# A change to a kernel

A Trainium2 kernel in Tile. Each change is traced through the code before it is run; then its result is given, and at the end why.

## The inputs

From the reference program:

~~~python
D_MODEL = 1024
BATCH = 1
SEQ = 256
DEPTH = 1
ATT_HEADS = 8
ATT_HEAD_DIM = 128
ATT_WIDTH = ATT_HEADS * ATT_HEAD_DIM
MOBA_BLOCK = 256
MOBA_TOPK = 3
Q_CHUNK = 128
ROPE_THETA = 500000.0
ROPE_DIM = ATT_HEAD_DIM // 4
GDN_HEADS = 8
GDN_KDIM = 128
GDN_VDIM = 128
GDN_KWIDTH = GDN_HEADS * GDN_KDIM
GDN_VWIDTH = GDN_HEADS * GDN_VDIM
CONV_WIDTH = 4
GDN_CHUNK = 64
EPS = 1e-6
NEG = -1e30
IN_SPLITS = [ATT_WIDTH, ATT_WIDTH, ATT_WIDTH, ATT_WIDTH,
             GDN_KWIDTH, GDN_KWIDTH, GDN_VWIDTH, GDN_VWIDTH,
             GDN_HEADS, GDN_HEADS,
             D_MODEL, D_MODEL]
IN_COLS = int(sum(IN_SPLITS))
IN_OFFSETS = [int(o) for o in np.cumsum(IN_SPLITS)[:-1]]
PLE_DIM = 256
MLA_HEADS = 8
MLA_NOPE_DIM = 64
MLA_ROPE_DIM = 32
MLA_V_DIM = 64
Q_LORA_RANK = 384
KV_LORA_RANK = 256
SB_HEADS = 8
SB_HEAD_DIM = 64
MLA_WIDTH = MLA_HEADS * MLA_V_DIM
SB_WIDTH = SB_HEADS * SB_HEAD_DIM
MIX_WIDTH = MLA_WIDTH + SB_WIDTH
ROPE_THETA_2 = 10000.0
Q_BLOCK = 128
def setup_inputs(seed=0):
    out = dict(first_inputs(seed))
    for name, value in second_inputs(seed + 1).items():
        if name != "x":
            out[name + "_2"] = value
    return out
def setup_inputs(seed=0):
    import zlib
    import numpy as np
    out = dict(_drawn_inputs(seed))
    spreads = {}
    factors = {'b_router_2': 2.797, 'b_gu_2': 8.0, 'b_dn_2': 8.0, 'g_ple_2': 22.497}
    for name, (base, spread) in spreads.items():
        noise = np.random.default_rng([zlib.crc32(name.encode()), seed]).standard_normal(out[name].shape)
        drawn = base * np.exp(spread * noise) if base else spread * noise
        out[name] = __import__('jax').numpy.asarray(drawn.astype(out[name].dtype))
    for name, factor in factors.items():
        out[name] = (out[name] * factor).astype(out[name].dtype)
    return out
~~~

## The kernel

This version passes the check below. Parts that the changes do not touch are left out, as marked.

~~~python
from contextlib import ExitStack
import concourse.bass as bass
import concourse.tile as tile
from concourse import mybir
from concourse._compat import with_exitstack
F32 = mybir.dt.float32
F32R = mybir.dt.float32r
I32 = mybir.dt.int32
U32 = mybir.dt.uint32
AF = mybir.ActivationFunctionType
ALU = mybir.AluOpType
AX = mybir.AxisListType
P = 128
S = 256
D = 1024
# ... lines 16 to 18 left out
B = 16
# ... lines 20 to 47 left out
    off, at = {}, 0
# ... lines 49 to 55 left out
def tile_net(ctx: ExitStack, tc: tile.TileContext, a: dict, dbg=None):
    nc = tc.nc
    V, A, G, T, SY = nc.vector, nc.scalar, nc.gpsimd, nc.tensor, nc.sync
    dbg = dbg or {}
    cst = ctx.enter_context(tc.tile_pool(name="cst", bufs=1))
    st = ctx.enter_context(tc.tile_pool(name="st", bufs=1))
    sm = ctx.enter_context(tc.tile_pool(name="sm", bufs=4))
    hres = cst.tile([P, 2, D], F32, name="hres")
# ... lines 64 to 73 left out
    gmo = cst.tile([P, D], F32, name="gmo")
# ... lines 75 to 77 left out
    RAW, HL = 3, 2
    raws = [(st, "raw", RAW)]
    parts = [(st, HL)]
    count = [0, 0]
    def slots():
        return sum(n_ for _, _, n_ in raws)
    def load(src, kc, n, pool=None, rows="(k p) n -> p k n"):
        if pool is None:
            i = count[0] % slots()
            count[0] += 1
            for pool, name, nb in raws:
# ... lines 89 to 91 left out
        else:
            (pool, nb), name = pool, "raw"
        raw = pool.tile([P, 2048], F32, name=name, bufs=nb)
        SY.dma_start(raw[:, :kc * n].rearrange("p (k n) -> p k n", k=kc), src.rearrange(rows, p=P))
        return raw
    def piece(src, kc, n, raw=None, by=None):
        if raw is None:
            raw = load(src, kc, n)
        i = count[1] % sum(n_ for _, n_ in parts)
        count[1] += 1
        pool, nb = parts[0] if i < parts[0][1] else parts[1]
        hi = pool.tile([P, 2048], F32R, name="whi", bufs=nb)
        lo = pool.tile([P, 2048], F32R, name="wlo", bufs=nb)
        m = kc * n
        split(hi[:, :m], lo[:, :m], raw[:, :m], by)
        v = lambda t: t[:, :m].rearrange("p (k n) -> p k n", k=kc)
        return v(hi), v(lo)
# ... lines 109 to 115 stand in the diff
            if i < wide:
                hi, lo = r_ if isinstance(r_, tuple) else piece(None, 4, 512, r_)
                pcs.append([(hi[:, k], lo[:, k]) for k in range(4)])
            else:
                pcs.append([])
                for q in range(2):
                    h_ = w.tile([P, 2, 512], F32R, name="w4")
                    l_ = w.tile([P, 2, 512], F32R, name="w4")
                    split(h_, l_, r_[:, q * 1024:(q + 1) * 1024].rearrange("p (k n) -> p k n", k=2))
                    pcs[-1] += [(h_[:, k], l_[:, k]) for k in range(2)]
# ... lines 126 to 138 stand in the diff
        for k0 in range(0, nk, step):
            kc = min(step, nk - k0)
            hi, lo = piece(w[k0 * P:(k0 + kc) * P], kc, n, raw and raw[k0 // step])
            for t in range(2):
                ts = slice(t * P, (t + 1) * P)
                for k in range(kc):
                    first, last = k0 + k == 0, k0 + k == nk - 1
                    T.matmul(ps[t][:, :n], xh[:, k0 + k, ts], hi[:, k], start=first, stop=False)
                    T.matmul(ps[t][:, :n], xh[:, k0 + k, ts], lo[:, k], start=False, stop=False)
                    T.matmul(ps[t][:, :n], xl[:, k0 + k, ts], hi[:, k], start=False, stop=last)
                    yield 3 * n / 2400.0
        for t in range(2):
            evac(t, ps[t][:, :n])
        yield 0.0
    def proj_tok_first(pp, w, xh, xl, n, evac, between, raw=(None, None)):
        step = 2048 // n
        pcs = [piece(w[k0 * P:min(k0 + step, 8) * P], min(step, 8 - k0), n, raw[k0 // step]) for k0 in (0, step)]
        for t in range(2):
            ts = slice(t * P, (t + 1) * P)
            ps = pp.tile([P, 512], F32, name="pm")
            for k in range(8):
                hi, lo = (x_[:, k % step] for x_ in pcs[k // step])
                T.matmul(ps[:, :n], xh[:, k, ts], hi, start=k == 0, stop=False)
                T.matmul(ps[:, :n], xh[:, k, ts], lo, start=False, stop=False)
                T.matmul(ps[:, :n], xl[:, k, ts], hi, start=False, stop=k == 7)
            evac(t, ps[:, :n])
            if t == 0:
                between()
    def proj_T_g(pp, w, xh, xl, nk, evac, raw=None):
        ps = [pp.tile([P, 512], F32, name="pm") for _ in range(2)]
        for k0 in range(0, nk, 4):
            hi, lo = piece(w[k0 * P:(k0 + 4) * P], 4, 512, raw and raw[k0 // 4])
            for b in range(2):
                for j in range(2):
                    ns = slice((2 * b + j) * P, (2 * b + j + 1) * P)
                    o = ps[b][:, j * 256:(j + 1) * 256]
                    for k in range(4):
                        first = k0 + k == 0 and j == 0
                        last = k0 + k == nk - 1 and j == 1
                        T.matmul(o, hi[:, k, ns], xh[:, k0 + k], start=first, stop=False)
                        T.matmul(o, hi[:, k, ns], xl[:, k0 + k], start=False, stop=False)
                        T.matmul(o, lo[:, k, ns], xh[:, k0 + k], start=False, stop=last)
                    yield 1.3
        for b in range(2):
            evac(b, ps[b].rearrange("p (j t) -> p j t", j=2))
# ... lines 184 to 191 left out
    def together(fill, gens, per=2.5):
        gens = list(gens)
        while True:
# ... lines 195 to 201 left out
            while fill is not None and (t < per or not gens):
                r = next(fill, None)
                if r is None:
# ... lines 205 to 209 left out
            if fill is None and not gens:
# ... lines 211 to 214 left out
        def tile(self, shape, dt, name):
            return self.pool.tile(shape, dt, name=name, bufs=self.bufs[name])
    class Pair:
        def __init__(self, w):
            self.t = [w.tile([P, 4, S], F32R, name="w4") for _ in range(2)]
        def __getitem__(self, key):
            _, c, sl = key if len(key) == 3 else (*key, slice(None))
            return self.t[c // 4][:, c % 4, sl]
        def part(self, c0, n, sl=slice(None)):
            assert c0 // 4 == (c0 + n - 1) // 4
            return self.t[c0 // 4][:, c0 % 4:c0 % 4 + n, sl]
    class Room:
        def __init__(self):
            t = st.tile([P, 2048], F32R, name="raw", bufs=RAW)
# ... lines 229 to 231 left out
        def part(self, c0, n, sl=slice(None)):
# ... lines 233 to 238 left out
    def rsqrt(ss, n, scale, eps, name):
        t = sm.tile([P, 16], F32, name="rs_t")
        r = sm.tile([P, 16], F32, name=name)
        V.tensor_scalar(t[:, :n], ss, scale, eps, ALU.mult, ALU.add)
        G.tensor_tensor(r[:, :n], t[:, :n], cc("nhalf")[:, :n], ALU.pow)
# ... lines 244 to 251 left out
    def split(hi, lo, src, by=None):
        A.copy(hi, src)
        (by or V).tensor_tensor(lo, src, hi.bitcast(F32), ALU.subtract)
# ... lines 255 to 264 left out
    def norm_T(wk, pm, x, gname, xh, xl, tiles=(0, 1)):
        us = {}
        for t in tiles:
            ss = sm.tile([P, 1], F32, name="n_ss")
            u = us[t] = wk.tile([P, D], F32, name="w4")
            A.activation(u, x[:, t], AF.Square, accum_out=ss)
            r = rsqrt(ss, 1, 1.0 / D, EPS, "n_r")
            V.tensor_scalar(u, x[:, t], r[:, :1], None, ALU.mult)
        for t in tiles:
            for b in range(2):
                ps = pm.tile([P, 4, P], F32, name="pm")
# ... lines 276 to 279 left out
                ts = slice(t * P, (t + 1) * P)
                split(xh.part(4 * b, 4, ts), xl.part(4 * b, 4, ts), uT)
    def softmax_T(wk, pm, heads, qT, kT, scale, normalise, res, wp=None):
        rsum = sm.tile([P, 2, 4], F32, name="sf_r")
        p1 = (wp or wk).tile([P, 4, 256], F32, name="w4")
        p0 = (wp or wk).tile([P, 4, 256], F32, name="w4")
        for t in range(2):
# ... lines 287 to 289 left out
            ssum = sm.tile([P, 4], F32, name="sf_s")
            mx = sm.tile([P, 4], F32, name="sf_m")
            for b in range(t + 1):
                ps = pm.tile([P, per, kn], F32, name="pm")
# ... lines 294 to 298 left out
            V.tensor_reduce(mx, pr[:, :, :kn], AX.X, ALU.max)
            V.tensor_scalar(mx, mx, -scale, None, ALU.mult)
            for j in range(4):
                A.activation(pr[:, j, :kn], pr[:, j, :kn], AF.Exp, bias=mx[:, j:j + 1], scale=scale,
                             accum_out=ssum[:, j:j + 1])
# ... lines 304 to 310 left out
            ps = pm.tile([P, 4, P], F32, name="pm")
# ... lines 312 to 324 left out
    keep = Pool(ctx.enter_context(tc.tile_pool(name="keep", bufs=1)), w4=4)
    ORDER = "01kstvo"
    cp = ctx.enter_context(ExitStack())
    pp = cp.enter_context(tc.tile_pool(name="pp", bufs=4, space=bass.MemoryType.PSUM))
    with ExitStack() as c1:
        both = ctx.enter_context(tc.tile_pool(name="both", bufs=1))
        pm = c1.enter_context(tc.tile_pool(name="ps", bufs=4, space=bass.MemoryType.PSUM))
        c2 = c1.enter_context(ExitStack())
        wk = c2.enter_context(tc.tile_pool(name="wk", bufs=1))
# ... lines 334 to 336 left out
        ps = pm.tile([P, P], F32, name="pm")
        transpose(ps[:, :16], v0)
        V.tensor_copy(vT[:, :16], ps[:, :16])
        xh = Pair(w)
        xl = Pair(w)
        norm_T(w, pm, x, "pre_norm_w", xh, xl)
# ... lines 343 to 346 left out
        first = [load(w_in[k0 * P:(k0 + 4) * P, 4096:4608], 4, 512) for k0 in (0, 4)]
# ... lines 348 to 350 left out
        at = 0
# ... lines 352 to 357 left out
        ps = pm.tile([P, P], F32, name="pm")
# ... lines 359 to 366 left out
        def angles():
            posi = sm.tile([P, 2], I32, name="posi", bufs=1)
            SY.dma_start(posi, a["positions_2"].rearrange("o (t p) -> p (o t)", p=P))
            posf = sm.tile([P, 2], F32, name="posf", bufs=1)
            V.tensor_copy(posf, posi)
            ang = sm.tile([P, 2, 16], F32, name="ang", bufs=1)
            kk = sm.tile([P, 2, 16], F32, name="angk", bufs=1)
# ... lines 374 to 403 left out
        def decays():
            hi, lo = piece(w_in[:, 8192:8208], 8, 16)
            ps = pp.tile([16, 256], F32, name="pm")
            for k in range(8):
                T.matmul(ps, hi[:, k], xh[:, k], start=k == 0, stop=False)
                T.matmul(ps, hi[:, k], xl[:, k], start=False, stop=False)
                T.matmul(ps, lo[:, k], xh[:, k], start=False, stop=k == 7)
# ... lines 411 to 414 left out
            ps = pm.tile([P, 2, 16], F32, name="pm")
# ... lines 416 to 421 left out
            ea = sm.tile([P, 8], F32, name="ea")
            A.activation(ea, alog, AF.Exp)
            sp = sm.tile([P, 2, 8], F32, name="sp")
# ... lines 425 to 430 left out
            ps = pm.tile([P, 4, 8], F32, name="pm")
# ... lines 432 to 434 left out
            Gc = sm.tile([P, 8], F32, name="Gc")
# ... lines 436 to 441 left out
        def conv_half(hh, res):
            for i in range(3):
                cv = w.tile([P, 4, S], F32, name="w4")
                def ev(b, ps, i=i, cv=cv):
                    xpad = wk.tile([P, 2, 260], F32, name="xpad", bufs=2)
                    V.memset(xpad[:, :, 0:3], 0.0)
                    A.copy(xpad[:, :, 3:259], ps)
                    for j in range(2):
                        ct = i * 8 + hh * 4 + 2 * b + j
                        o = cv[:, 2 * b + j]
                        V.tensor_scalar(o, xpad[:, j, 3:259], vec("conv_w", 72 + ct), None, ALU.mult)
                        for tap in (2, 1, 0):
                            V.scalar_tensor_tensor(o, xpad[:, j, tap:tap + 256], vec("conv_w", tap * 24 + ct), o,
                                                   ALU.mult, ALU.add)
                    o = cv[:, 2 * b:2 * b + 2]
                    th = w.tile([P, 2, S], F32, name="w2")
                    A.activation(th, o, AF.Tanh, scale=0.5)
                    V.scalar_tensor_tensor(o, th, 1.0, o, ALU.add, ALU.mult)
                base = 4096 + i * 1024 + hh * 512
                yield from proj_T_g(pp, w_in[:, base:base + 512], xh, xl, 8, ev, first if hh == i == 0 else None)
# ... lines 462 to 479 left out
        def inverse(X, out):
            V.tensor_copy(out, cc("eyes")[:64].rearrange("p (r c) -> p r c", r=B))
            tmp = w.tile([P, B, B], F32, name="w1")[:64]
            for j in range(B - 1):
                n, m = B - 1 - j, j + 1
                o = out[:, m:, :m]
                V.tensor_tensor(tmp[:, :n, :m], bc(X[:, j, m:], m), bm(out[:, j, :m], n), ALU.mult)
                V.tensor_tensor(o, o, tmp[:, :n, :m], ALU.subtract)
        def four(f):
            ps = pm.tile([P, 4, P], F32, name="pm")
# ... lines 490 to 494 left out
        def gdn_half(hh, cq, ck, cv):
            hs = slice(hh * 4, hh * 4 + 4)
# ... lines 497 to 501 left out
            for t in range(2):
                ts = slice(t * P, (t + 1) * P)
# ... lines 504 to 512 left out
                for nm, src, sc in (("q", cq, P ** -0.5), ("k", ck, None)):
                    dst = tk[nm] = w.tile([P, 4, P], F32, name="w2")
                    ps = four(lambda j, o: transpose(o, src[:, j, ts]))
                    sq = w.tile([P, 4, P], F32, name="w2")
                    A.activation(sq, ps, AF.Square)
                    ss = sm.tile([P, 4], F32, name="l_ss")
                    V.tensor_reduce(ss, sq, AX.X, ALU.add)
# ... lines 520 to 525 left out
                V.tensor_tensor(kb, tk["k"], bc(bet[:, t, hs], P), ALU.mult)
                if t == 0:
                    V.tensor_tensor(kdec, tk["k"], bc(kdf[:, hs], P), ALU.mult)
                ps = four(lambda j, o: transpose(o, cv[:, j, ts]))
                V.tensor_tensor(vb[:, t], ps, bc(hbet[:, t, hs], P), ALU.mult)
                yield 0.0
                for src, dst in ((tk["k"], KT[:, :, ts]), (kb, KQ[t][:, :, 0]), (tk["q"], KQ[t][:, :, 1])):
# ... lines 533 to 536 left out
                for b in range(2):
                    ps = pm.tile([P, 2, 2, P], F32, name="pm")
                    for j in range(2):
                        T.matmul(ps[:, j], KT[:, 2 * b + j, ts], KQ[t][:, 2 * b + j], start=True, stop=True)
# ... lines 541 to 546 left out
            X = w.tile([P, B, B], F32, name="w1")[:64]
            SY.dma_start(X, blocks_of(whole))
            yield 0.0
            Y = w.tile([P, B, B], F32, name="w1")[:64]
            inverse(X, Y)
# ... lines 552 to 565 left out
            for li, s in enumerate(LEVELS):
                ev = [Ts[t].rearrange("p h (b o s) -> p h b o s", o=2, s=s)[:, :, :, 0] for t in range(2)]
                ys, pss = [], []
                for t in range(2):
                    ps = pm.tile([P, 4, 64], F32, name="pm")
                    for j in range(4):
                        T.matmul(ps[:, j], MT[t][:, j], ev[t][:, j], start=True, stop=True)
# ... lines 573 to 578 left out
                        ps = pm.tile([P, 4, 64], F32, name="pm")
# ... lines 580 to 583 left out
                for t in range(2):
                    ps = pm.tile([P, 4, 64], F32, name="pm")
                    for j in range(4):
                        T.matmul(ps[:, j], TT[t][:, j], ys[t][:, j], start=True, stop=True)
                    V.tensor_tensor(ev[t], ev[t], ps.rearrange("p h (b s) -> p h b s", s=s), ALU.subtract)
# ... lines 589 to 615 left out
            V.tensor_tensor(o[:, 1], ps, bc(expG[:, 1, hs], P), ALU.mult)
# ... lines 617 to 634 left out
        def attn_proj(hh, tok):
            for i, nm in enumerate("qkv"):
                z = w.tile([P, 2, 4, P], F32, name="w4")
                def ev(t, ps, z=z, nm=nm):
                    p3 = ps.rearrange("p (h d) -> p h d", h=4)
                    A.copy(z[:, t], p3)
                    if nm != "v":
                        rope(w, z[:, t, :, 0:32], p3[:, :, 0:32], cc("cosa")[:, t * 32:t * 32 + 32],
                             cc("sina")[:, t * 32:t * 32 + 32], 4)
# ... lines 644 to 646 left out
        def attn_half(hh, tok):
# ... lines 648 to 657 left out
            PT, _ = res[0]
# ... lines 659 to 664 left out
            ps = pm.tile([P, 4, P], F32, name="pm")
# ... lines 666 to 670 left out
        def z_half(base, hh, res):
            sz = w.tile([P, 4, S], F32, name="w4")
            def ev(b, ps):
                th = w.tile([P, 2, S], F32, name="w2")
                A.activation(th, ps, AF.Tanh, scale=0.5)
                V.scalar_tensor_tensor(sz[:, 2 * b:2 * b + 2], th, 1.0, ps, ALU.add, ALU.mult)
            yield from proj_T_g(pp, w_in[:, base + hh * 512:base + hh * 512 + 512], xh, xl, 8, ev)
            res.append(sz)
        def gate_half(br, hh, res):
            gt = w.tile([P, 4, S], F32, name="w4")
            def ev(b, ps):
                A.activation(gt[:, 2 * b:2 * b + 2], ps, AF.Tanh, scale=0.5)
# ... lines 683 to 690 left out
            ps = pm.tile([P, 2, 2, P], F32, name="pm")
# ... lines 692 to 724 left out
        for br, (sz, wn) in enumerate(((sza, "w_branch_a"), (szb, "w_branch_b"))):
# ... lines 726 to 729 left out
            for hh in range(2):
                def ev(b, ps, br=br, hh=hh):
                    g = gates[br * 2 + hh][:, 2 * b:2 * b + 2]
                    m = mg[hh][:, 2 * b:2 * b + 2]
                    if br == 0:
                        V.scalar_tensor_tensor(m, g, 1.0, ps, ALU.add, ALU.mult)
                    else:
                        V.scalar_tensor_tensor(g, g, 1.0, ps, ALU.add, ALU.mult)
                        V.tensor_tensor(m, m, g, ALU.add)
# ... lines 739 to 748 left out
        ssq = sm.tile([P, 2, 2], F32, name="po_ss")
        def ev(t, nh, ps):
            o = oo[t][:, nh * 512:nh * 512 + 512]
            A.copy(o, ps)
            j = w.tile([P, 512], F32, name="w2")
            A.activation(j, ps, AF.Square, accum_out=ssq[:, t, nh:nh + 1])
            if nh == 0:
                return
            s1 = sm.tile([P, 1], F32, name="po_s1")
            V.tensor_tensor(s1, ssq[:, t, 0:1], ssq[:, t, 1:2], ALU.add)
            r = rsqrt(s1, 1, 1.0 / D, EPS, "n_r")
            V.scalar_tensor_tensor(oo[t], oo[t], r[:, :1], pnw, ALU.mult, ALU.mult)
            V.tensor_tensor(hres[:, t], hres[:, t], oo[t], ALU.add)
            if t == 0:
                norm_T(w, pm, hres, "g_attn_2", xh, xl, (0,))
        xh = Pair(keep)
        xl = Pair(keep)
# ... lines 766 to 783 left out
        def latent(src, n, c0_, gname):
            for t in range(2):
                ts = slice(t * P, (t + 1) * P)
# ... lines 787 to 796 left out
                ps = pm.tile([P, 4, P], F32, name="pm")
# ... lines 798 to 801 left out
                split(lh.part(c0_, m, ts), ll.part(c0_, m, ts), uT[:, :m])
                yield 0.0
        def lora(g):
            def ev(t, ps):
                p3 = ps.rearrange("p (h d) -> p h d", h=4)
                q3 = qtok[t][:, 4 * g:4 * g + 4]
                A.copy(q3[:, :, 0:64], p3[:, :, 0:64])
                rope(w, q3[:, :, 64:96], p3[:, :, 64:96], c2f[:, t], s2f[:, t], 4)
            yield from proj_tok_g(pp, a["w_uq_2"][0][:, g * 384:(g + 1) * 384], lh, ll, 3, 384, ev)
# ... lines 811 to 814 left out
            yield from proj_tok_g(pp, a["w_ukv_2"][0][:, g * 512:(g + 1) * 512], View(lh, 4), View(ll, 4), 2, 512, ev2)
        def mla(g):
# ... lines 817 to 821 left out
                    ps = pm.tile([P, 4, P], F32, name="pm")
# ... lines 823 to 830 left out
                ps = pm.tile([P, 4, 64], F32, name="pm")
# ... lines 832 to 836 left out
            ready.append(g)
        SC = 64 ** -0.5
        uneg = w.tile([P, P], F32, name="w1")
        def stick(g, qsT, ksT):
# ... lines 841 to 845 left out
            for par in range(2):
                rs = slice(64 * par, 64 * par + 64)
                hs = slice(2 * par, 2 * par + 2)
                z0 = pm.tile([P, 2, S], F32, name="pm")
                z1 = pm.tile([P, 2, P], F32, name="pm")
# ... lines 851 to 856 left out
                for z, sp, ls in ((z0, sp0[:, hs], ls0[:, hs]), (z1, sp1[:, hs], ls1[:, hs])):
# ... lines 858 to 871 left out
                ps = pm.tile([P, 2, S], F32, name="pm")
# ... lines 873 to 877 left out
            ps = pm.tile([P, 4, P], F32, name="pm")
# ... lines 879 to 887 left out
            for t in range(2):
                ps = pm.tile([P, 4, 64], F32, name="pm")
                for j in range(4):
                    hs = slice((4 * g + j) * 64, (4 * g + j) * 64 + 64)
                    i = 2 * (j % 2) + j // 2
                    T.matmul(ps[:, j], ls0[:, i, t * P:(t + 1) * P], vs[0][:, 0, hs], start=True, stop=t == 0)
                    if t:
                        T.matmul(ps[:, j], ls1[:, i], vs[0][:, 1, hs], start=False, stop=True)
                A.copy(late[0][:, t, 4 * g:4 * g + 4], ps)
                yield 0.0
        wo, pcs, acc, turned, ready, vs = [], [], [], [], [], []
        def out_T(src, t, c0_, gname):
            ts = slice(t * P, (t + 1) * P)
            sf = src[:, t].rearrange("p h d -> p (h d)")
            sq = w.tile([P, 512], F32, name="w2")
            ss = sm.tile([P, 1], F32, name="n_ss")
            A.activation(sq, sf, AF.Square, accum_out=ss)
            r = rsqrt(ss, 1, 1.0 / 512, EPS, "n_r")
            V.tensor_scalar(sq, sf, r[:, :1], None, ALU.mult)
            ps = pm.tile([P, 4, P], F32, name="pm")
# ... lines 908 to 912 left out
            split(mh.part(c0_, 4, ts), ml.part(c0_, 4, ts), uT)
        def out_part(t, nh, hi, lo, c0_):
            ts = slice(t * P, (t + 1) * P)
            mh, ml = turned
            ps = acc[2 * t + nh]
            for k in range(4):
                T.matmul(ps, mh[:, c0_ + k, ts], hi[:, k], start=c0_ + k == 0, stop=False)
                T.matmul(ps, mh[:, c0_ + k, ts], lo[:, k], start=False, stop=False)
                T.matmul(ps, ml[:, c0_ + k, ts], hi[:, k], start=False, stop=c0_ + k == 7)
        def out_first():
            while len(ready) < 2:
                yield 0.0
            turned.extend(Pair(keep) for _ in range(2))
# ... lines 926 to 928 left out
            pcs.extend(piece(None, 4, 512, w_) for w_ in wo[:2])
            acc.extend(pp.tile([P, 512], F32, name="pm") for _ in range(4))
            for t in range(2):
                out_part(t, 0, *pcs[0], 0)
                yield 0.0
        def fill2():
            proj_tok_first(pp, w_in2[:, 0:384], xh, xl, 384, lambda t, ps: A.copy(cq[:, t], ps),
                           lambda: norm_T(w, pm, hres, "g_attn_2", xh, xl, (1,)))
            yield latent(cq, 384, 0, "g_cq_2")
            yield from proj_tok_g(pp, w_in2[:, 384:672], xh, xl, 8, 288, lambda t, ps: A.copy(ckv[:, t], ps))
# ... lines 939 to 942 left out
            yield from proj_T_g(pp, w_in2[:, 672:1184], xh, xl, 8, lambda b, ps: A.activation(qsT[:, 2 * b:2 * b + 2], ps, AF.Copy, scale=SC))
            for c_ in ORDER:
# ... lines 945 to 950 left out
                elif c_ == "k":
                    yield from proj_T_g(pp, w_in2[:, 1184:1696], xh, xl, 8, lambda b, ps: A.copy(ksT[:, 2 * b:2 * b + 2], ps))
                elif c_ == "v":
                    v_ = w.tile([P, 2, 512], F32, name="w4")
                    yield from proj_tok_g(pp, w_in2[:, 1696:2208], xh, xl, 8, 512, lambda t, ps: A.copy(v_[:, t], ps))
# ... lines 956 to 960 left out
                else:
                    wo.extend(rows_piece(a["w_o_2"][0], i) for i in (0, 2, 1, 3))
# ... lines 963 to 966 left out
        for t in range(2):
            out_part(t, 1, *pcs[1], 0)
        count[1] = 0
        rest = [piece(None, 4, 512, wo[2])]
        count[0] = 0
    RAW2 = 4
    raw2 = ctx.enter_context(tc.tile_pool(name="raw2", bufs=1))
    raws[:] = [(raw2, "raw", RAW2), (st, "raw", RAW), (raw2, "whi", 2), (raw2, "wlo", 2), (st, "whi", HL), (st, "wlo", HL)]
    parts.append((raw2, 2))
    NE = 32
# ... lines 977 to 979 left out
    EMB = 12
    def pieces(units):
        for i in range(len(units) + 1):
            if i < len(units):
                rs = [p["row"]() for p in units[i]["places"]]
                for k in range(8):
                    for r in rs:
                        yield wgu[bass.ds(r + k * P, P)], 1, 2 * D, "(k p) n -> p k n"
            if i:
                rs = [p["row"]() for p in units[i - 1]["places"]]
                for q in range(4):
                    for r in rs:
                        yield wdn[bass.ds(r + q * 2 * P, 2 * P)], 2, D, "(p k) n -> p k n"
            if i == EMB:
                yield a["w_ple_proj_2"][0], 2, D, "(k p) n -> p k n"
    def ahead_or_none(order):
        for src, kc, m, rows in order:
            return load(src, kc, m, None, rows), kc, m
    def ahead(order, n, pool=None):
        return [(load(src, kc, m, pool, rows), kc, m) for src, kc, m, rows in (next(order) for _ in range(n))]
    def in_register(ap):
        r = []
        def row():
            if not r:
                r.append(nc.values_load(ap, engines=[mybir.EngineType.SP], min_val=0, max_val=NE - 1) * D)
            return r[0]
        return row
    with ExitStack() as c3:
        kp = c3.enter_context(tc.tile_pool(name="kp", bufs=1))
# ... lines 1009 to 1028 left out
        def place(i):
# ... lines 1030 to 1032 left out
            return dict(v=v, g=col(gate, gp), bias=lambda: bguT[:, i],
                        row=(lambda: i * D) if i < NS else in_register(eidi[0:1, i:i + 1]))
# ... lines 1035 to 1040 left out
        with ExitStack() as c4:
            wk = c4.enter_context(tc.tile_pool(name="wk3", bufs=1))
            pm = c4.enter_context(tc.tile_pool(name="pm3", bufs=4, space=bass.MemoryType.PSUM))
            ones, ustr = cc("ones"), cc("ustr")
            places = [place(i) for i in range(NE)]
            units = [unit(places[:1], 0)]
            for i in range(1, NE):
                if len(units[-1]["places"]) == 1 and DBL not in (i, i - 1):
                    units[-1]["places"].append(places[i])
                else:
                    units.append(unit([places[i]], i))
            order = pieces(units)
            ready = ahead(order, RAW + RAW2 + 4)
            rr, ut = [], []
            us = [wk.tile([P, D], F32, name="u", bufs=2) for _ in range(2)]
            uTs = [wk.tile([P, 8, P], F32, name="uT", bufs=2) for _ in range(2)]
            ssq = sm.tile([P, 2, 2], F32, name="po_ss")
            def turn(t, b):
                hs = slice(b * 512, b * 512 + 512)
                ps = pm.tile([P, 4, P], F32, name="pm")
# ... lines 1061 to 1063 left out
                V.tensor_tensor(us[t][:, hs], hres[:, t, hs], gmo[:, hs], ALU.mult)
                sq = wk.tile([P, 512], F32, name="sq")
                A.activation(sq, hres[:, t, hs], AF.Square, accum_out=ssq[:, t, b:b + 1])
                if b:
                    s1 = sm.tile([P, 1], F32, name="po_s1")
                    V.tensor_tensor(s1, ssq[:, t, 0:1], ssq[:, t, 1:2], ALU.add)
                    rr.append(rsqrt(s1, 1, 1.0 / D, EPS, "n_r"))
            def choose(t):
                lg = lgs[t]
                ps = pm.tile([P, NE], F32, name="pm")
# ... lines 1074 to 1085 left out
            rest.append(piece(None, 4, 512, wo[3]))
# ... lines 1087 to 1100 left out
            ps = pm.tile([P, 3, NE], F32, name="pm")
# ... lines 1102 to 1109 left out
            for t in range(2):
                ut.append(keep.tile([P, D], F32, name="w4"))
                A.activation(ut[t], us[t], AF.Copy, scale=rr[t][:, :1])
        def gates():
            for t in range(2):
# ... lines 1115 to 1119 left out
                sg = kp.tile([P, 1], F32, name="sg", bufs=2)
                V.tensor_reduce(sg, lg, AX.X, ALU.add)
                V.reciprocal(sg, sg)
                V.tensor_scalar(gate[:, t], lg, sg, None, ALU.mult)
# ... lines 1124 to 1140 left out
        def changes():
            V.tensor_scalar(n0, o0, -1.0, 1.0, ALU.mult, ALU.add)
            for src, dst, own in ((vm_, vp, vo), (gate, gp, None)):
# ... lines 1144 to 1146 left out
                V.tensor_reduce(e, x2, AX.X, ALU.add)
# ... lines 1148 to 1154 left out
            x3 = wk.tile([P, NE, 16], F32, name="sw", bufs=4)
            V.tensor_tensor(x3, bguT, bc(o0, 16), ALU.mult)
            e = kp.tile([P, 16], F32, name="e16")
            V.tensor_reduce(e, x3.rearrange("p e c -> p c e"), AX.X, ALU.add)
# ... lines 1159 to 1163 left out
        def overflow():
# ... lines 1165 to 1169 left out
            cs = [ce, kp.tile([P, NE], F32, name="cs")]
            V.tensor_copy(cs[1], ov)
            for i in range(5):
                s_, d_ = cs[(i + 1) % 2], cs[i % 2]
# ... lines 1174 to 1181 left out
        wk = c3.enter_context(tc.tile_pool(name="wk4", bufs=1))
        ph = c3.enter_context(tc.tile_pool(name="ph", bufs=4, space=bass.MemoryType.PSUM))
        pm = c3.enter_context(tc.tile_pool(name="pm4", bufs=4, space=bass.MemoryType.PSUM))
        def mm(*x_, **y_):
            return tc.keep_in_program_order(T.matmul(*x_, **y_))
# ... lines 1187 to 1189 left out
        def gather(b):
# ... lines 1191 to 1199 left out
            for z in range(2):
                ps = pm.tile([P, 4, P], F32, name="pm")
                for c_ in range(4):
                    ds_ = slice((4 * z + c_) * P, (4 * z + c_ + 1) * P)
# ... lines 1204 to 1207 left out
        def scatter_rows(b):
# ... lines 1209 to 1215 left out
            ps = pm.tile([P, 2, P], F32, name="pm")
# ... lines 1217 to 1221 left out
            V.tensor_reduce(b["gs"], ps.rearrange("p t k -> p (t k)"), AX.X, ALU.add)
            yield
        def activation(b, z):
            kd = kind(b)
            n = 1 if kd == "single" else 2
            m = 8 // n
            if z < n:
                gl = []
                for i in range(2):
                    ps = pm.tile([P, m, 64 * n], F32, name="pm")
                    for c_ in range(m):
                        q, k = (z * m + c_) // 2, c_ % 2
                        h = b["hs"][i][:, q * 2 * P + k:(q + 1) * 2 * P:2]
                        if n == 1:
                            mm(ps[:, c_], h, cc("fold"), start=True, stop=True)
                        else:
                            turn_(ps[:, c_], h)
                    gl.append(ps)
                for i in range(2):
                    ps = gl[i]
                    g = gl[i] = wk.tile([P, m, 64 * n], F32, name="sw", bufs=4)
                    cs = slice(i * 8 + z * m, i * 8 + z * m + m)
                    if kd == "pair":
                        bi = bguT[:, b["at"]:b["at"] + 2, cs].rearrange("p e c -> p c e")
                        bi = bi[:, :, :, None].broadcast_to([P, m, 2, 64])
                        V.tensor_tensor(g.rearrange("p c (e s) -> p c e s", e=2), ps.rearrange("p c (e s) -> p c e s", e=2), bi, ALU.add)
                    else:
                        V.tensor_tensor(g, ps, bc(b["places"][0]["bias"]()[:, cs], 64 * n), ALU.add)
                    if i:
                        V.tensor_scalar(g, g, 7.0, -7.0, ALU.min, ALU.max)
                    else:
                        V.tensor_scalar(g, g, 7.0, None, ALU.min)
                        A.activation(g, g, AF.Silu, scale=1.702)
                g, l = gl
                V.scalar_tensor_tensor(g, l, 1.0, g, ALU.add, ALU.mult)
                act = wk.tile([P, m, 64 * n], F32, name="act", bufs=4)
                A.activation(act, g, AF.Copy, scale=1 / 1.702)
                b["act"].append(act)
                yield
        def gated(b, yp, room):
            b["y"] = yh, yl = [wk.tile([P, D], F32R, name=nm, bufs=nb) for nm, nb in (room or (("yh", 1), ("yl", 1)))]
            for n_ in range(2):
                ns = slice(n_ * 512, n_ * 512 + 512)
                A.activation(yh[:, ns], yp[n_], AF.Copy, scale=b["gs"])
                V.scalar_tensor_tensor(yl[:, ns], yp[n_], b["gs"], yh[:, ns].bitcast(F32), ALU.mult, ALU.subtract)
        def combine(b, tiles=(0, 1)):
            for t in tiles:
                pss = [pm.tile([P, 512], F32, name="pm") for _ in range(2)]
                for nh in range(2):
                    ns = slice(nh * 512, nh * 512 + 512)
                    for i, y in enumerate(b["y"]):
                        mm(pss[nh], b["oh"][:, t], y[:, ns], start=i == 0, stop=i == 1)
# ... lines 1274 to 1277 left out
        def bias_of(ev):
            br = wk.tile([P, 512], F32, name="sw", bufs=4)[:8, :2 * P]
            SY.dma_start(br, a["b_gu_2"][0].rearrange("e (q f) -> e q f", f=2 * P)[bass.ds(ev, 1)].rearrange("o q f -> (o q) f"))
            ps = pm.tile([P, 2, 8], F32, name="pm")
            for k in range(2):
                turn_(ps[:, k], br[:, k::2])
# ... lines 1284 to 1290 stand in the diff
                while len(ready) < slots() - 1:
                    r = ahead_or_none(order)
                    if r is None:
                        return
                    ready.append(r)
            def nxt():
                if not ready:
                    ready.extend(ahead(order, 1))
                raw, kc, m = ready.pop(0)
                return raw[:, :kc * m].rearrange("p (k n) -> p k n", k=kc)
            def products(kd, outs, chunk, x, ws, z, nchunks, js=(0, 1)):
                for j in js:
                    o = outs[j]
                    sl = slice(j * 512, j * 512 + 512)
# ... lines 1305 to 1307 left out
                    for i in range(2):
                        if kd == "pair":
                            c_, w_, zz = chunk, ws[i], z
                            first, last = c_ == 0, c_ == nchunks - 1
                        else:
                            c_ = chunk + i
                            w_, zz = (ws[i], z) if len(ws) == 2 else (ws[0], z + i)
                            first, last = c_ < 2, c_ >= nchunks - 2
                        mm(o[64 * i:64 * i + 64], x(i, c_), w_[:, zz, sl], start=first, stop=last)
# ... lines 1317 to 1320 left out
            def flush():
                for g in todo:
                    drain(g)
                todo.clear()
            def after(i):
                todo.extend(f(nxt) for f in more.get(i, ()))
            drain(gather(units[0]))
            after(-1)
            flush()
            done = []
            for i in range(n + 1):
                if i < n:
                    b = units[i]
                    kd = kind(b)
                    xs = b["xs"]
                    x = lambda h, c_: xs[:, c_] if h is None else xs[:, c_, 64 * h:64 * h + 64] if kd == "pair" else xs[:, c_, :64]
                    hp = [ph.tile([P, 512], F32, name="ph") for _ in range(4)]
# ... lines 1338 to 1344 left out
                    b["hs"] = [wk.tile([P, D], F32, name="hs", bufs=2) for _ in range(2)]
                    for j in (0, 2, 1, 3):
                        (V.tensor_copy if j // 2 else A.copy)(b["hs"][j // 2][:, j % 2 * 512:j % 2 * 512 + 512], hp[j])
                    for u_ in units[i + 1:i + 2]:
                        start(gather(u_))
                    sc = scatter_rows(b)
                    next(sc)
# ... lines 1352 to 1357 stand in the diff
                    act = b["act"]
                    m = 8 // len(act)
                    half = lambda t_, c_: t_[:, c_ % m]
                    x = lambda h, c_: (half(act[c_ // m], c_) if h is None else
                                       half(act[c_ // m], c_)[:, 64 * h:64 * h + 64] if kd == "pair" else half(act[c_ // m], c_))
                    yp = [pm.tile([P, 512], F32, name="pm") for _ in range(2)]
                    for q in range(4):
                        ws = [nxt() for _ in b["places"]]
                        for z in range(0, 2, 2 if kd == "single" else 1):
                            products(kd, yp, 2 * q + z, x, ws, z, 8)
                        refill()
                    gated(b, yp, room or ((("hs", 2), ("hs", 2)) if i == n - 1 else None))
                    if i == n:
# ... lines 1371 to 1378 stand in the diff
            bdn.extend(wk.tile([P, 512], F32, name="bdn", bufs=2) for _ in range(2))
            for nh in range(2):
                nc.gpsimd.dma_start(bdn[nh][:NE], a["b_dn_2"][0][:, nh * 512:nh * 512 + 512])
            yield
        def biases(nxt):
            gT = wk.tile([P, 2, P], F32, name="gT")
            ps = pm.tile([P, 2, P], F32, name="pm")
# ... lines 1386 to 1389 left out
            for nh in range(2):
                for t in range(2):
                    ns = slice(nh * 512, nh * 512 + 512)
                    ps = pm.tile([P, 512], F32, name="pm")
                    mm(ps, gT[:NE, t], bdn[nh][:NE], start=True, stop=True)
                    V.tensor_tensor(hres[:, t, ns], hres[:, t, ns], ps, ALU.add)
                    yield
        bdn, nov = [], []
        def blocks(nxt):
            nov.append(nc.values_load(novi[0:1, 0:1], min_val=0, max_val=NJ))
# ... lines 1400 to 1406 stand in the diff
                    ji = wk.tile([P, 2], I32, name="ji")
                    cur = wk.tile([P, 2, 2], F32, name="cur")
                    oh = wk.tile([P, NE], F32, name="oh")
                    x1 = wk.tile([P, NE], F32, name="x1")
                    bs = wk.tile([P, 2], F32, name="bs")
                    jf = wk.tile([P, 1], F32, name="jf")
                    V.tensor_copy(jf, iota16[:, bass.ds(jv, 1)])
                    V.tensor_scalar(x1, st0, jf, None, ALU.is_le)
                    V.scalar_tensor_tensor(oh, ce, jf, x1, ALU.is_gt, ALU.mult)
                    V.tensor_scalar(x1, st0, jf, -64.0, ALU.subtract, ALU.mult)
                    V.scalar_tensor_tensor(x1, o0, 64.0, x1, ALU.mult, ALU.add)
                    V.tensor_scalar(x1, x1, 65.0, None, ALU.add)
                    V.tensor_tensor(x1, x1, oh, ALU.mult)
                    V.tensor_reduce(bs[:, 0:1], x1, AX.X, ALU.add)
                    V.tensor_tensor(x1, oh, iota32, ALU.mult)
                    V.tensor_reduce(bs[:, 1:2], x1, AX.X, ALU.add)
                    V.tensor_copy(ji, bs)
                    for t in range(2):
                        V.tensor_tensor(x1, oh, selp[:, t], ALU.mult)
                        V.tensor_reduce(cur[:, 0, t:t + 1], x1, AX.X, ALU.add)
                        V.tensor_tensor(x1, oh, gate[:, t], ALU.mult)
                        V.tensor_reduce(cur[:, 1, t:t + 1], x1, AX.X, ALU.add)
                    V.tensor_scalar(cur[:, 0], cur[:, 0], bs[:, 0:1], None, ALU.subtract)
                    ej = nc.values_load(ji[0:1, 1:2], engines=[mybir.EngineType.SP], min_val=0, max_val=NE - 1)
                    bi = bias_of(ej)
                    one = [unit([dict(row=lambda: ej * D, v=[lambda t: cur[:, 0, t:t + 1]],
                                      g=lambda t: cur[:, 1, t:t + 1], bias=lambda: bi)], 0)]
# ... lines 1434 to 1441 stand in the diff
            yield
        def embed(nxt):
            pt = emb[0]
            w_ = nxt()
            ps = pm.tile([P, 2, 2, P], F32, name="pm")
# ... lines 1447 to 1449 left out
            pT = wk.tile([P, 2, S], F32, name="sw", bufs=4)
            V.tensor_copy(pT, ps.rearrange("p k t q -> p k (t q)"))
            yield
            pv.extend(keep.tile([P, D], F32, name="w4") for _ in range(2))
            for t in range(2):
                for nh in range(2):
                    ps = pm.tile([P, 512], F32, name="pm")
                    for k in range(2):
                        mm(ps, pT[:, k, t * P:(t + 1) * P], w_[:, k, nh * 512:nh * 512 + 512], start=k == 0, stop=k == 1)
# ... lines 1459 to 1482 stand in the diff
            drain(combine(last, (t,)))
            for b in range(2):
                ps = pm.tile([P, 4, P], F32, name="pm")
                for j in range(4):
                    transpose(ps[:, j], hres[:, t, (4 * b + j) * P:(4 * b + j + 1) * P])
                uT = wk.tile([P, 4, P], F32, name="sw", bufs=4)
                V.tensor_tensor(uT, ps, bc(vecs("g_ple_2", 4 * b, 4), P), ALU.mult)
                split(xh.part(4 * b, 4, ts), xl.part(4 * b, 4, ts), uT)
            for b in range(2):
# ... lines 1492 to 1514 stand in the diff
                    V.tensor_scalar(o, o, r[:, :1], None, ALU.mult)
# ... lines 1516 to 1522 stand in the diff
        "b_dn_2", "g_ple_2", "w_ple_gate_2", "w_ple_proj_2", "g_final_2"]
def kernel(**inputs):
    import numpy as np
    import concourse.bacc as bacc
    from concourse.bass_utils import run_bass_kernel_spmd
# ... lines 1528 to 1533 left out
    aps["out"] = nc.dram_tensor("out_0_dram", (1, S, D), F32, kind="ExternalOutput").ap()
# ... lines 1535 to 1538 left out
~~~

## The check

Each version is built for the chip and then run in the instruction-level simulator with its race detector on. The run must end, and the outputs must be finite and agree with the reference within bounds. A version can fail by a data race, a semaphore race, a deadlock, NaN or inf, wrong values, a read of memory that it has not written, or a refusal by the build. The simulator fills memory that was never written with NaN and refuses most reads of bytes that still belong to an earlier tile. Tile gives a tile its slot at its first write; tiles of one tag take their slots in the order in which the code first writes them, while other ready work may be reordered; a deadlock over slots is found when the kernel is built.

## Change 1, to the kernel above

~~~diff
--- before.py
+++ after.py
@@ -109,7 +109,7 @@
     def rows_piece(W, i, pool=None):
         nh, k0 = i // 2, (i % 2) * 4
         return load(W[k0 * P:(k0 + 4) * P, nh * 512:(nh + 1) * 512], 4, 512, pool)
-    def proj_rows(pp, w, W, xh, xl, evac, raw=(), wide=2, name="pm"):
+    def proj_rows(pp, w, W, xh, xl, evac, raw=(), wide=2, name="pm", halves=False):
         pcs = []
         for i in range(4):
             r_ = raw[i] if i < len(raw) else rows_piece(W, i)
@@ -126,13 +126,17 @@
         for t in range(2):
             ts = slice(t * P, (t + 1) * P)
             for nh in range(2):
-                ps = pp.tile([P, 512], F32, name=name)
-                for k in range(8):
-                    hi, lo = pcs[2 * nh + k // 4][k % 4]
-                    T.matmul(ps, xh[:, k, ts], hi, start=k == 0, stop=False)
-                    T.matmul(ps, xh[:, k, ts], lo, start=False, stop=False)
-                    T.matmul(ps, xl[:, k, ts], hi, start=False, stop=k == 7)
-                evac(t, nh, ps)
+                for h in (0, 1) if halves and t and nh else (None,):
+                    ps = pp.tile([P, 512], F32, name=name)
+                    cs = slice(0, 512)
+                    if h is not None:
+                        ps, cs = ps[:, :256], slice(h * 256, h * 256 + 256)
+                    for k in range(8):
+                        hi, lo = (x_[:, cs] for x_ in pcs[2 * nh + k // 4][k % 4])
+                        T.matmul(ps, xh[:, k, ts], hi, start=k == 0, stop=False)
+                        T.matmul(ps, xh[:, k, ts], lo, start=False, stop=False)
+                        T.matmul(ps, xl[:, k, ts], hi, start=False, stop=k == 7)
+                    evac(t, nh, ps) if h is None else evac(t, nh, ps, h)
     def proj_tok_g(pp, w, xh, xl, nk, n, evac, raw=None):
         ps = [pp.tile([P, 512], F32, name="pm") for _ in range(2)]
         step = min(nk, 2048 // n)
@@ -1284,7 +1288,7 @@
             bi = wk.tile([P, 16], F32, name="bie")
             V.tensor_copy(bi.rearrange("p (q k) -> p k q", k=2), ps)
             return bi
-        def run(units, order, ready, more=None, room=None):
+        def run(units, order, ready, more=None, room=None, ahead_of_last=None):
             more = more or {}
             n = len(units)
             def refill():
@@ -1352,6 +1356,8 @@
                     todo += [activation(b, 0), sc, activation(b, 1)]
                     if i == n - 1:
                         flush()
+                if i == n and ahead_of_last:
+                    ahead_of_last()
                 if i:
                     b = units[i - 1]
                     kd = kind(b)
@@ -1371,8 +1377,7 @@
                         done.append(b)
                     else:
                         todo.append(combine(b))
-                if i != n - 1:
-                    flush()
+                flush()
                 after(i)
             return done[0]
         def load_biases(nxt):
@@ -1400,7 +1405,7 @@
             yield
         def further():
             every = raws[:]
-            raws[:] = [(st, "raw", RAW)]
+            raws[:] = [(st, "whi", HL)]
             count[0] = 0
             with tc.If(nov[0] > 0):
                 with tc.For_i(0, nov[0]) as jv:
@@ -1434,8 +1439,9 @@
                     for _ in combine(run(one, pieces(one), [], None, (("hs", 2), ("hs", 2)))):
                         pass
             raws[:] = every
+            gate_w.extend(rows_piece(a["w_ple_gate_2"][0], i, big) for i in range(4))
         big = raw2, RAW2
-        pv, emb = [], []
+        pv, emb, gate_w = [], [], []
         def load_embed(nxt):
             emb.append(wk.tile([P, 2, 256], F32, name="bdn", bufs=2))
             nc.gpsimd.dma_start(emb[0], a["p_2"][0, 0].rearrange("(t p) d -> p t d", p=P))
@@ -1459,24 +1465,24 @@
                     A.copy(pv[t][:, nh * 512:nh * 512 + 512], ps)
                     yield
         first = [lambda nxt, g=g: g() for g in (chosen, gates, changes, overflow)]
-        last = run(units, order, ready, {-1: first, 2: [load_biases], 3: [biases], 4: [blocks], 6: [load_embed], EMB - 1: [embed]})
+        last = run(units, order, ready, {-1: first, 2: [load_biases], 3: [biases], 4: [blocks], 6: [load_embed], EMB - 1: [embed]}, None, further)
         if "h3" in dbg:
             SY.dma_start(dbg["h3"].rearrange("(t p) d -> p t d", p=P), hres)
             return
         count[1] = 0
-        gate_w = [rows_piece(a["w_ple_gate_2"][0], i, big) for i in range(4)]
         gate_w[0] = piece(None, 4, 512, gate_w[0])
-        further()
-        count[1] = 1
         gf = wk.tile([P, D], F32, name="xs", bufs=2)
         SY.dma_start(gf, a["g_final_2"][None, :].broadcast_to([P, D]))
         xh = Room()
         xl = Room()
         ssq = sm.tile([P, 2, 2], F32, name="po_ss")
         rr = []
-        def total(t):
+        def total(t, n=2):
             s1 = sm.tile([P, 1], F32, name="po_s1")
-            V.tensor_tensor(s1, ssq[:, t, 0:1], ssq[:, t, 1:2], ALU.add)
+            if n == 2:
+                V.tensor_tensor(s1, ssq[:, t, 0:1], ssq[:, t, 1:2], ALU.add)
+            else:
+                V.tensor_reduce(s1, ssq[:, t], AX.X, ALU.add)
             return rsqrt(s1, 1, 1.0 / D, EPS, "n_r")
         for t in range(2):
             ts = slice(t * P, (t + 1) * P)
@@ -1492,23 +1498,26 @@
                 sg = wk.tile([P, 512], F32, name="sw", bufs=4)
                 A.activation(sg, hres[:, t, b * 512:b * 512 + 512], AF.Square, accum_out=ssq[:, t, b:b + 1])
             rr.append(total(t))
-            for i in ((1, 2), (3,))[t]:
-                gate_w[i] = piece(None, 4, 512, gate_w[i])
-        ssq = sm.tile([P, 2, 2], F32, name="po_ss")
+            if t == 0:
+                gate_w[1:] = [piece(None, 4, 512, g_, by) for g_, by in zip(gate_w[1:], (V, G, G))]
+        ssq = sm.tile([P, 2, 3], F32, name="po_s3", bufs=1)
         og = {}
-        def ev(t, nh, ps):
-            ns = slice(nh * 512, nh * 512 + 512)
+        def ev(t, nh, ps, h=None):
+            cs = slice(0, 512) if h is None else slice(h * 256, h * 256 + 256)
+            ns = slice(nh * 512 + cs.start, nh * 512 + cs.stop)
             o = hres[:, t, ns]
-            sg = wk.tile([P, 512], F32, name="sw", bufs=4)
+            sg = wk.tile([P, 512], F32, name="sw", bufs=4)[:, cs]
             A.activation(sg, ps, AF.Sigmoid, scale=rr[t][:, :1])
             V.tensor_tensor(sg, sg, pv[t][:, ns], ALU.mult)
             V.tensor_tensor(o, o, sg, ALU.add)
-            A.activation(sg, o, AF.Square, accum_out=ssq[:, t, nh:nh + 1])
-            og[nh] = wk.tile([P, D], F32, name="hs", bufs=2)[:, :512]
-            V.tensor_tensor(og[nh], o, gf[:, ns], ALU.mult)
-            if nh == 0:
+            i = nh + (h or 0)
+            A.activation(sg, o, AF.Square, accum_out=ssq[:, t, i:i + 1])
+            if not h:
+                og[nh] = wk.tile([P, D], F32, name="hs", bufs=2)[:, :512]
+            V.tensor_tensor(og[nh][:, cs], o, gf[:, ns], ALU.mult)
+            if nh == 0 or h == 0:
                 return
-            r = total(t)
+            r = total(t, 2 + t)
             for b in range(2):
                 o = og[b]
                 if b:
@@ -1516,7 +1525,7 @@
                 else:
                     A.activation(o, o, AF.Copy, scale=r[:, :1])
                 SY.dma_start(a["out"][0, t * P:(t + 1) * P, b * 512:b * 512 + 512], o)
-        proj_rows(ph, None, None, xh, xl, ev, gate_w, 4, "ph")
+        proj_rows(ph, None, None, xh, xl, ev, gate_w, 4, "ph", True)
 _INS = ["x", "pre_norm_w", "w_in", "conv_w", "a_log", "dt_bias", "gdn_norm_w", "w_branch_a", "w_branch_b", "w_out",
         "post_norm_w", "p_2", "positions_2", "w_in_2", "g_attn_2", "g_cq_2", "w_uq_2", "g_ckv_2", "w_ukv_2",
         "g_out_mla_2", "g_out_sb_2", "w_o_2", "g_moe_2", "w_router_2", "b_router_2", "w_gu_2", "b_gu_2", "w_dn_2",
~~~

### Trace

1. Hunks, in order.
- `proj_rows` gains `halves`; for t=1, nh=1 it makes two PSUM tiles, each used as `ps[:, :256]`, with weights sliced by `cs`.
- `run` gains `ahead_of_last`, called at `i == n` before the last down projection; `flush()` becomes unconditional.
- `further` loads from `(st, "whi", HL)` instead of `(st, "raw", RAW)`, and after its loop loads `gate_w` into raw2 "raw" (4 slots).
- `gate_w` is created early; `further()` and `count[1] = 1` leave the tail.
- `total` gains `n`; gate pieces 1 to 3 are all split at t=0, two of them by `G`.
- `ssq` becomes [P, 2, 3] under tag "po_s3"; `ev` takes `h`.

2. Can `further`'s loop now starve? Its loads take st "whi" slots while the last unit's down weights still sit in `ready`, unread. The matmuls go through `keep_in_program_order`, so the loop's matmuls precede the last unit's. A pending piece in st "whi" would therefore be a cycle. The slot order must be counted.
`raws` lists raw2 raw 4 (0-3), st raw 3 (4-6), raw2 whi 2 (7-8), raw2 wlo 2 (9-10), st whi 2 (11-12), st wlo 2 (13-14): 15 slots. `count[0] = 0` stands just before that list is made. `pieces` yields per place 8 up and 4 down loads: 32 places give 384, plus one for `EMB`, 385 in all, indices 0 to 384. The grouping by `DBL` does not change the total.
If the last unit is a pair, its down pieces are 377 to 384. Since 375 = 25·15, these fall on 2 to 9: raw2 raw (two), st raw (all three), raw2 whi (both), one raw2 wlo. If it has one place they are 381 to 384, on 6 to 9. Neither case touches 11 or 12. The old choice, st raw, would have collided; the new one does not.

3. Who held slots 11 and 12 last? Indices 371 and 372. With a final pair these lie before 377, in the previous unit's down pieces or the last unit's up pieces, both consumed at `i == n - 1` or earlier. With a final single, indices up to 380 are likewise consumed there. All those readers precede `ahead_of_last()`.

4. Are all 385 loads issued before `raws` is swapped? `refill` loads while `len(ready) < slots() - 1`, that is 14. At `i == n - 1` it runs after each q of the previous unit's down projection; at most 8 pieces remain after that, so the order is exhausted. The inner `run` has its own `ready` and `order`, and the outer `refill` at `i == n` finds nothing.

5. Two slots within the loop: does one step hold more than two pieces? In `products` a "single" unit takes `ws` of two pieces, or one with `z + i`. Two live pieces fit two slots, and `slots() - 1` = 1 bounds the prefetch. The up loop's own lines (1338 to 1344) are left out; the printed `len(ws) == 2` suggests at most two.

6. `gate_w.extend` takes all four raw2 "raw" slots, two of which still hold pieces 377 and 378 in the pair case. The writes of two gate tiles must wait for matmuls later in the code. These DMAs stand outside the If. The last matmuls need weights already loaded, `act`, and PSUM, none of which waits on the gate loads or on a later SP transfer. The wait is one-way and resolves after q=0. No later tile uses that tag.

7. Other tiles live across the loop.
- "hs": unit n-2's y is put there by `i == n - 1`. The inner run writes "hs" too, so the combine must come first; the now unconditional `flush()` drains it at `i == n - 1`. The last unit's own "hs" readers are the activations, flushed at `if i == n - 1: flush()`.
- "act": 4 slots; the last unit holds at most 2, the inner single unit 1.
- `yh`/`yl`: the inner run is given the hs room, so the last unit's y later gets free slots.
- `gs`: two units' scales already overlap at `i == n - 1`, since the `flush()` in `if i == n - 1: flush()` drains the scatter for i before `gated` for i-1. The allocation line is hidden; the overlap needed now is the same two.
- PSUM: the last `hp` are copied out and `yp` is not yet made, so ph and pm start free.

8. Is addition order a fault? `combine` of the overflow unit adds into `hres` before the last combine instead of after the last down projection; both forms add it before `drain(combine(last, (t,)))`. `nov` is filled at `4: [blocks]`, `ce` and `st0` in `-1`. `gate_w`, `big` and `further` are bound before `run` is called.

9. Pieces: `count[1] = 0`, `gate_w[0]` takes index 0 (st), then 1 (st), 2 and 3 (raw2) follow. That gives two of each tag per pool, so the removal of `count[1] = 1` changes nothing. The former contents, down weights in raw2 whi and loop weights in st whi, have earlier readers. `zip(gate_w[1:], (V, G, G))` gives three entries, all tuples for `proj_rows`. `G.tensor_tensor` reads raw and hi and writes lo, all SBUF, so the Trainium skill's bar on GpSimd touching PSUM is not met. This elementwise subtract on GpSimd is slower, not illegal.

10. `proj_rows` halves by hand. t=0: h is None, two full tiles. t=1, nh=0: full. nh=1, h=0: `cs` 0:256, columns 512:768; h=1: `cs` 256:512, columns 768:1024. The k=0 matmul has `start`, k=7 the stop; each half owns its PSUM tile and thus its bank, so one half's start clears no bits of the other's. Five "ph" tiles on four slots: the fifth waits for the t=0 evacuation. Other callers keep three-argument `evac`.

11. `ev`: sums go to i = 0, 1 at t=0, and 0, 1, 2 at t=1 (1 + h). `total(t, 2 + t)` adds two columns at t=0 and reduces three at t=1; ssq[:, 0, 2] is never written and never read. The return test `nh == 0 or h == 0` lets h=None and h=1 through. `if not h` allocates `og` at h=None or 0, so h=1 fills the upper half of the same tile before the scale and the store. `sg[:, cs]` matches `ps` at 256 columns. "po_s3" adds 24 bytes per partition before padding; no total can be formed.

12. Weighing: no fault found. The riskiest access is the overflow loop's loads into st "whi" while the last down weights are pending; `raws[:] = [(st, "whi", HL)]` with indices 377 to 384 on slots 2 to 9 closes it. The remainder is hidden lines and the tile-framework handling of tiles pending across a conditional loop. The forecast is a pass.

Verdict before the run: it passes the check (chance of passing: 82 in 100).

### Result

The version passed the check. It also gave the right result on a Trainium2 chip.

## Why change 1 passed

A near version deadlocked:

~~~text
DeadlockException: Deadlock detected!
Tile hs_10269 (needed by I-10135, BassTileConditionalBlock from kernel.py::1411) is waiting for a slot of tag 'hs' (without tag= or offset=, a tile's tag is its name) of pool 'wk4' (bufs=2); all of that tag's slots are held by hs_10129, hs_10130.
Tile whi_10456 (needed by I-10458, InstTensorCopy from kernel.py::257) is waiting for a slot of tag 'whi' (without tag= or offset=, a tile's tag is its name) of pool 'raw2' (bufs=2); all of that tag's slots are held by whi_10029, whi_10039.
If the tiles on a line above must be live at the same time, raise bufs= for their tag or give some of them another tag.
[cut]
~~~

From that version to this one:

~~~diff
--- before.py
+++ after.py
@@ -1378,6 +1378,5 @@
                     else:
                         todo.append(combine(b))
-                if i != n - 1:
-                    flush()
+                flush()
                 after(i)
             return done[0]
~~~

The easiest place to break is tag "hs", which has two slots. At `i == n - 1`, `room or ((("hs", 2), ("hs", 2)) if i == n - 1 else None)` puts unit n-2's `yh` and `yl` there, and their reader `combine(b)` is only appended to `todo`. The next trip calls `ahead_of_last()`, which is `further`; its inner `run` allocates "hs" tiles inside the conditional loop. The unconditional `flush()` emits that combine before the loop, so the slots can be released.

The near version kept `if i != n - 1:`, leaving the combine to be emitted after the conditional block, and `mm` passes its matmuls through `tc.keep_in_program_order`, so they cannot move ahead of the block's matmuls. The message fits: hs_10269, needed by a BassTileConditionalBlock, waits while hs_10129 and hs_10130 hold both slots; likely these are that `yh` and `yl`. The second line, whi_10456 blocked by whi_10029 and whi_10039 in raw2, is likely a consequence: last down weights whose matmuls stand behind the stuck block. Before the change, `further()` ran after `run` had returned, and the flush at `i == n` had already emitted the combine.

The deciding rule, from the code's order plus the message: a tile's last reader must be emitted before a block that needs its slot when that reader is kept in program order behind the block. The version also gave the right result on a chip.

The trace in hindsight. Step 7 decided it: "the now unconditional `flush()` drains it at `i == n - 1`" is exactly what the near run tests. The recount agrees: 15 slots, 385 loads, 377 to 384 on slots 2 to 9, five "ph" tiles, 24 bytes. Step 12 ranked the st "whi" loads riskiest; the near run shows "hs" breaking first, though step 7 had closed it. Step 5 rested on the hidden up loop, step 7's `gs` on a hidden allocation, and step 2 on hidden slot-choice lines in `load`; the pass settles those doubts for the simulated build. Step 7 did not trace the last unit's `b["oh"]` across the loop, which also passed.

To carry over. When a conditional loop is moved earlier in a Tile kernel, list each tag it allocates and check that deferred generators reading that tag's live tiles are drained before it, unless the tag has slots enough for those tiles and the loop's together.
